# A change to a kernel

A Trainium2 kernel in Tile for eight cores. Each change is traced through the code before it is run; then its result is given, and at the end why.

## The inputs

From the reference program:

~~~python
D_MODEL = 1024
BATCH = 1
SEQ = 256
DEPTH = 2
GRID_W = 64
CTX_LEN = 256
EPS = 1e-6
CONV_CH = 512
CONV_WIDTH = 31
N_HEADS = 8
HEAD_DIM = 64
V_DIM = 2 * HEAD_DIM
QK_W = N_HEADS * 2 * HEAD_DIM
ATTN_W = N_HEADS * V_DIM
Q_BLOCK = 128
ROPE_BASE = 10000.0
POOL_CH = 512
POOL_WINDOWS = (2, 4, 8, 16)
POOL_GROUP = POOL_CH // len(POOL_WINDOWS)
N_BRANCH = 3
D_FF = -(-(8 * D_MODEL) // (3 * 256)) * 256
N_MOD = 6
COL_A = 0
COL_Q = COL_A + 2 * CONV_CH
COL_K = COL_Q + QK_W
COL_V = COL_K + QK_W
COL_P = COL_V + ATTN_W
COL_G = COL_P + POOL_CH
IN_W = COL_G + N_BRANCH * D_MODEL
kernel_name = "hybrid_conv_diffattn_pool_dit_block"
~~~

The reference program's inputs, by name, type and shape, before any split over the cores:

~~~text
x: bfloat16 [1, 256, 1024]
c: bfloat16 [1, 1024]
ctx: bfloat16 [1, 256, 1024]
c_ctx: bfloat16 [1024]
w_mod: bfloat16 [2, 1024, 6144]
b_mod: bfloat16 [2, 6144]
g_pre_mix: bfloat16 [2, 1024]
g_post_mix: bfloat16 [2, 1024]
w_in: bfloat16 [2, 1024, 7680]
b_gate: bfloat16 [2, 3072]
conv_w: bfloat16 [2, 31, 512]
conv_b: bfloat16 [2, 512]
conv_ln_g: bfloat16 [2, 512]
conv_ln_b: bfloat16 [2, 512]
w_conv_out: bfloat16 [2, 512, 1024]
lam_q1: bfloat16 [2, 64]
lam_k1: bfloat16 [2, 64]
lam_q2: bfloat16 [2, 64]
lam_k2: bfloat16 [2, 64]
subln_g: bfloat16 [2, 128]
w_attn_out: bfloat16 [2, 1024, 1024]
w_pool_group: bfloat16 [2, 4, 128, 128]
pool_scale: bfloat16 [2, 512]
w_pool_out: bfloat16 [2, 512, 1024]
w_out: bfloat16 [2, 1024, 1024]
g_pre_ffn: bfloat16 [2, 1024]
g_post_ffn: bfloat16 [2, 1024]
w_ffn_in: bfloat16 [2, 1024, 5632]
w_ffn_out: bfloat16 [2, 2816, 1024]
~~~

## The kernel

This version passes the check below. Parts that the changes do not touch are left out, as marked.

~~~python
import math
import numpy as np
import concourse.bass as bass
import concourse.tile as tile
from concourse import mybir
from concourse.masks import make_identity
BF = mybir.dt.bfloat16
F16 = mybir.dt.float16
F32 = mybir.dt.float32
ACT = mybir.ActivationFunctionType
ALU = mybir.AluOpType
AX = mybir.AxisListType
# ... lines 13 to 17 left out
def _rope_tables():
# ... lines 19 to 23 left out
    for p in range(128):
# ... lines 25 to 27 left out
        sg = -1.0 if j < 16 else 1.0
# ... lines 29 to 46 left out
def kernel(tc, ins, outs):
# ... lines 48 to 54 left out
    es = ExitStack()
    with es:
        es.enter_context(tc.manual_schedule(engines={mybir.EngineType.PE, mybir.EngineType.Activation, mybir.EngineType.DVE}))
# ... lines 58 to 60 left out
        sm = es.enter_context(tc.sbuf_pool(name="sm", bufs=3))
        psp = es.enter_context(tc.psum_pool(name="psp", bufs=8))
        def ps(name, shape=(128, 512), dt=F32):
            return psp.tile(list(shape), dt, name=name, tag="ps")
        def exch(dst, src, pattern, kind, stream, sizes=None):
            with tc.collective(replica_groups=GROUPS, shared_outs=[dst], sems=1, stream=stream) as cc:
                (r,) = cc.sems
                inc = cc.remote_dma_broadcast_einops(dst, src, remote_sem=r, sizes=sizes, **{kind: pattern})
                cc.wait_inc(r, inc, acquire=[dst])
# ... lines 70 to 81 left out
        W = [dict(), dict()]
        def win(l, key, cols):
            n = sum(c[1] for c in cols)
            t = wp.tile([128, 8, n], BF, name=f"w_{key}{l}")
            o = 0
            src = ins["w_in"][l].rearrange("(k p) c -> p k c", p=128)
            for base, n_ in cols:
                ld(t[:, :, o:o + n_], src[:, :, bass.ds(pid * n_ + base, n_)])
                o += n_
            W[l][key] = t
        def wmod_a(l):
            t = wp.tile([128, 8, 256], BF, name=f"wma{l}", tag="wma", bufs=1)
            ld(t[:], ins["w_mod"][l].rearrange("(k p) c -> p k c", p=128)[:, :, bass.ds(pid * 256, 256)])
            W[l]["ma"] = t
        def wmod_b(l):
            t = act.tile([128, 8, 512], BF, name=f"wmb{l}", tag="wmb", bufs=1)
# ... lines 98 to 100 left out
            W[l]["mb"] = t
        def wrest1(l):
            t = wp.tile([128, 4, 128], BF, name=f"w_yc{l}")
            ld(t[:], ins["w_pool_out"][l].rearrange("(g p) c -> p g c", p=128)[:, :, bass.ds(pid * 128, 128)])
            W[l]["yc"] = t
            t = wp.tile([128, 4, 128], BF, name=f"w_pg{l}")
            ld(t[:], ins["w_pool_group"][l].rearrange("g c d -> c g d"))
            W[l]["pg"] = t
            t = wp.tile([128, 4, 128], BF, name=f"w_ya{l}")
            ld(t[:], ins["w_conv_out"][l].rearrange("(q j) c -> q j c", j=4)[:, :, bass.ds(pid * 128, 128)])
            W[l]["ya"] = t
            t = wp.tile([128, 8, 128], BF, name=f"w_yb{l}")
            ld(t[:], ins["w_attn_out"][l].rearrange("(k p) c -> p k c", p=128)[:, :, bass.ds(pid * 128, 128)])
            W[l]["yb"] = t
            t = wp.tile([128, 1024], BF, name=f"w_o{l}")
            ld(t[:], ins["w_out"][l])
            W[l]["o"] = t
        def wffn(l):
            t = wp.tile([128, 2, 8, 352], BF, name=f"w_fi{l}")
            src = ins["w_ffn_in"][l].rearrange("(k p) c -> p k c", p=128)
            for kh in range(2):
                for h in range(2):
                    ld(t[:, h, 4 * kh:4 * kh + 4], src[:, 4 * kh:4 * kh + 4, bass.ds(pid * 352 + 2816 * h, 352)])
            W[l]["fi"] = t
            t = wp.tile([128, 3, 1024], BF, name=f"w_fo{l}")
            ld(t[:, 0:2], ins["w_ffn_out"][l][0:256, :].rearrange("(a p) c -> p a c", p=128))
            ld(t[0:96, 2], ins["w_ffn_out"][l][256:352, :])
            W[l]["fo"] = t
        def wgate(l):
            t = wp.tile([128, 3, 8, 128], BF, name=f"w_g{l}")
            src = ins["w_in"][l].rearrange("(k p) c -> p k c", p=128)
# ... lines 132 to 146 stand in the diff
            cw = ins["conv_w"][l]
            sl(t4[16 * l:16 * l + 15, :].rearrange("j (a c) -> j a c", a=2),
# ... lines 149 to 156 stand in the diff
        win(0, "glu", [(0, 64), (512, 64)])
        band = cst.tile([128, 2, 256], F16, name="band")
        sl(band[:], band_d[bass.ds(pid, 1), :, :, :].rearrange("o p a t -> p (o a) t"))
        lamr = cst.tile([128, 4, 2, 64], BF, name="lamr")
        for i, nm in enumerate(("lam_q1", "lam_k1", "lam_q2", "lam_k2")):
            sl(lamr[:, i], ins[nm][:, :].unsqueeze(0).to_broadcast([128, 2, 64]))
        t3 = cst.tile([64, 128], BF, name="t3")
        for i, nm in enumerate(("g_post_mix", "g_pre_ffn", "g_post_ffn")):
            sl(t3[16 * i:16 * i + 16, :], ins[nm].rearrange("l (k p) -> (l k) p", p=128))
        sl(t3[48:56, :], ins["pool_scale"].rearrange("l (k p) -> (l k) p", p=128))
# ... lines 167 to 169 left out
        for s, nm in (("x", "x"), ("c", "ctx")):
            xown_in[s] = act.tile([32, 1024], BF, name=f"xown_in_{s}", tag=f"za{s}", bufs=1)
            sl(xown_in[s][:], ins[nm][0][bass.ds(pid * 32, 32), :])
        lnp = cst.tile([128, 2, 2, 4], BF, name="lnp")
        for i, nm in enumerate(("conv_ln_g", "conv_ln_b")):
            sl(lnp[:, i], ins[nm].rearrange("l (q j) -> q l j", j=4))
# ... lines 176 to 179 left out
        wmod_a(1)
        wmod_b(1)
        win(1, "k", [(2048, 128)])
        win(1, "q", [(1024, 128)])
        win(1, "vp", [(3072, 128), (4096, 64)])
        win(1, "glu", [(0, 64), (512, 64)])
# ... lines 186 to 188 left out
        id16 = cst.tile([128, 128], F16, name="id16")
        make_identity(nc, id16[:])
        idb = cst.tile([128, 128], BF, name="idb")
        nc.vector.tensor_copy(idb[:], id16[:])
        id32 = cst.tile([128, 128], F32, name="id32")
        m2 = cst.tile([128, 64], F16, name="m2")
        perm = cst.tile([128, 128], F16, name="perm")
        def more_consts():
            nc.vector.tensor_copy(id32[:], id16[:])
            nc.vector.tensor_add(m2[:], id16[:, 0:64], id16[:, 64:128])
            pv, iv = (t[:].rearrange("p (a b c) -> p a b c", b=2, c=16) for t in (perm, id16))
            for b in range(2):
                nc.vector.tensor_copy(pv[:, :, b], iv[:, :, 1 - b])
        ones = cst.tile([128, 1], BF, name="ones")
# ... lines 203 to 207 left out
        upad = {}
        for s in "xc":
            upad[s] = cst.tile([128, 288], F16, name=f"upad_{s}")
            nc.gpsimd.memset(upad[s][:], 0.0)
        def rsqrt_cols(name, ss, n, scale, parts=128):
# ... lines 213 to 226 left out
        def mod_part(l, keys, stream):
            n = sum(W[l][key].shape[2] // 128 for key in keys)
            pt = ps(f"mod{keys[0]}{l}", (128, n, 2))
            o = 0
            offs = []
            for key in keys:
                nk_ = W[l][key].shape[2] // 128
                for j in range(nk_):
                    for k in range(8):
                        nc.tensor.matmul(pt[:, o + j], W[l][key][:, k, j * 128:(j + 1) * 128], sc[:, :, k], start=k == 0, stop=k == 7)
                offs.append((key, o, nk_))
                o += nk_
            snd = cst.tile([128, n, 2], F32, name=f"ms{keys[0]}{l}")
            nc.vector.tensor_copy(snd[:], pt[:])
            rcv = cst.tile([128, 8, n, 2], F32, name=f"mr{keys[0]}{l}")
            exch(rcv[:], snd[:], "R p j s -> S p R j s", "repeat", stream)
            for key, o_, nk_ in offs:
                modr[key, l] = rcv[:, :, o_:o_ + nk_]
# ... lines 245 to 249 left out
        bgh = cst.tile([128, 6], F32, name="bgh")
        cwT = cst.tile([128, 34], F32, name="cwT")
        lnh = cst.tile([128, 2, 2, 4], F32, name="lnh")
        lam_init = [0.8 - 0.6 * math.exp(-0.3 * l) for l in range(2)]
        nlam = cst.tile([128, 2], F32, name="nlam")
        def vec_first():
            pt = ps("bmTp", (128, 96), BF)
            nc.tensor.transpose(pt[:], t2[:], idb[0:96, 0:96])
            nc.vector.tensor_copy(bmT[:].rearrange("p l g -> p (l g)"), pt[:])
            pt = ps("vTp0", (128, 16), BF)
            nc.tensor.transpose(pt[:], t5[:], idb[0:16, 0:16])
            nc.vector.tensor_copy(vT[:, 0:16], pt[:])
        def vec_conv():
            pt = ps("cwTp", (128, 34), BF)
            nc.tensor.transpose(pt[:], t4[:], idb[0:34, 0:34])
            nc.vector.tensor_copy(cwT[:], pt[:])
        def vec_lam():
# ... lines 267 to 274 left out
            for l in range(2):
                nc.vector.tensor_scalar(out=nlam[:, l:l + 1], in0=nlam[:, l:l + 1], scalar1=-lam_init[l], scalar2=None, op0=ALU.add)
        def vec_rest():
            pt = ps("vTp", (128, 64), BF)
            nc.tensor.transpose(pt[:], t3[:], idb[0:64, 0:64])
            nc.vector.tensor_copy(vT[:, 16:80], pt[:])
            nc.vector.tensor_scalar(out=bgh[:], in0=vT[:, 74:80], scalar1=0.5, scalar2=None, op0=ALU.mult)
# ... lines 282 to 285 left out
        def own(s):
            pt = ps(f"xown_{s}", (128, 8, 32), BF)
            for k in range(8):
                nc.tensor.transpose(pt[:, k], xown_in[s][:, k * 128:(k + 1) * 128], idb[0:32, 0:32])
            xT[s] = cst.tile([128, 8, 32], F32, name=f"xT_{s}")
            nc.scalar.copy(xT[s][:], pt[:])
        D = {}
        PW = {}
        def prep_d(l):
            D[l] = wp.tile([128, 16, 64], F16, name=f"D{l}")
            nc.vector.tensor_tensor(D[l][:], m2[:].unsqueeze(1).to_broadcast([128, 16, 64]),
                                    cwT[:, 16 * l:16 * l + 16].unsqueeze(2).to_broadcast([128, 16, 64]), op=ALU.mult)
        def prep(l):
            pgT = wp.tile([128, 4, 128], BF, name=f"pgT{l}", tag="pgT", bufs=1)
            pt = ps(f"pgTp{l}", (128, 4, 128), BF)
            for g in range(4):
                nc.tensor.transpose(pt[:, g], W[l]["pg"][:, g], idb[:])
            nc.vector.tensor_copy(pgT[:], pt[:])
            ws = wp.tile([128, 4, 128], F16, name=f"wps{l}", tag="wps", bufs=1)
            nc.vector.tensor_tensor(ws[:], W[l]["yc"][:], pscale[:, l].unsqueeze(2).to_broadcast([128, 4, 128]), op=ALU.mult)
            pw = ps(f"pw{l}", (128, 4, 128))
            for g in range(4):
                gt = pgT[:, g].rearrange("p (q j) -> p j q", j=4)
                for j in range(4):
                    nc.tensor.matmul(pw[32 * g:32 * g + 32, j], gt[:, j], ws[:, g], start=True, stop=True,
                                     tile_position=(0, 32 * g))
            PW[l] = wp.tile([128, 4, 128], F16, name=f"PW{l}")
            nc.vector.tensor_copy(PW[l][:], pw[:])
        xhat = {}
        xss = {}
        def norm_a(s):
            ss = sm.tile([128, 2], F32, name=f"ss0{s}", tag="ss0")
            xss[s] = ss
            junk = act.tile([128, 1024], BF, name=f"junk{s}", tag="zn", bufs=1)
            nc.scalar.activation(junk[:], xin[s][:, 0], ACT.Square, accum_out=ss[:, 0:1])
            junk2 = act.tile([128, 1024], BF, name=f"junk2{s}", tag="zt", bufs=1)
            nc.vector.scalar_tensor_tensor(out=junk2[:], in0=xin[s][:, 1], scalar=1.0, in1=xin[s][:, 1], op0=ALU.mult, op1=ALU.mult, accum_out=ss[:, 1:2])
        def norm_b(s):
            r = rsqrt_cols(f"x0{s}", xss[s][:], 2, 1.0 / 1024)
            xhat[s] = act.tile([128, 2, 1024], F16, name=f"xhat{s}", tag=f"rs{s}", bufs=1)
# ... lines 326 to 339 stand in the diff
            nc.vector.tensor_tensor(m[:].rearrange("p (r j) s -> p r j s", j=2), modr["ma", l],
                                    bmT[:, l, 0:16].rearrange("p (r j) -> p r j", j=2).unsqueeze(3).to_broadcast([128, 8, 2, 2]), op=ALU.add)
            A = cst.tile([128, 2, 8], F32, name=f"A1_{l}")
            for i in range(2):
                nc.vector.scalar_tensor_tensor(out=A[:, i], in0=m[:, 8:16, i], scalar=1.0, in1=gain["pm"][:, l], op0=ALU.add, op1=ALU.mult)
            for i, s in enumerate("xc"):
                mod[l, s, "A1"] = A[:, i]
                mod[l, s, "B1"] = m[:, 0:8, i]
        def mod_fin_b(l):
            m = cst.tile([128, 32, 2], F32, name=f"mB{l}")
            nc.vector.tensor_tensor(m[:].rearrange("p (r j) s -> p r j s", j=4), modr["mb", l],
                                    bmT[:, l, 16:48].rearrange("p (r j) -> p r j", j=4).unsqueeze(3).to_broadcast([128, 8, 4, 2]), op=ALU.add)
            V = cst.tile([128, 2, 3, 8], F32, name=f"V{l}")
            for i, s in enumerate("xc"):
                nc.vector.tensor_tensor(V[:, i, 0], m[:, 0:8, i], gain["om"][:, l], op=ALU.mult)
                nc.vector.scalar_tensor_tensor(out=V[:, i, 1], in0=m[:, 16:24, i], scalar=1.0, in1=gain["pf"][:, l], op0=ALU.add, op1=ALU.mult)
                nc.vector.tensor_tensor(V[:, i, 2], m[:, 24:32, i], gain["of"][:, l], op=ALU.mult)
                mod[l, s, "G1"] = V[:, i, 0]
                mod[l, s, "A2"] = V[:, i, 1]
                mod[l, s, "G2"] = V[:, i, 2]
                mod[l, s, "B2"] = m[:, 8:16, i]
        hT = {}
        h0p = {}
        for s in "cx":
            hT[s] = act.tile([128, 8, 256], F16, name=f"h0{s}", tag=f"hT{s}", bufs=1)
            for k2 in range(4):
                pt = ps(f"h0p{s}{k2}", (128, 2, 256), F16)
                h0p[s, k2] = pt
                for kk in range(2):
                    k = 2 * k2 + kk
                    for t in range(2):
                        nc.tensor.transpose(pt[:, kk, t * 128:(t + 1) * 128], xhat[s][:, t, k * 128:(k + 1) * 128], id16[:])
        mod_fin_a(0)
        for s in "cx":
            for k in range(8):
                src = h0p[s, k // 2][:, k % 2]
                a_, b_ = mod[0, s, "A1"][:, k:k + 1], mod[0, s, "B1"][:, k:k + 1]
                if k % 2 == 0 and k < 6:
# ... lines 378 to 383 stand in the diff
        gt_ = {}
        CP = {}
        ZA = {}
        OG = {}
        def mm8(dst, w, h):
# ... lines 389 to 416 stand in the diff
                nc.vector.tensor_tensor(sh[:, h], p2[:], rope[:, 1, h], op=ALU.mult)
                nc.vector.tensor_add(dst, qk[:, h], sh[:, h])
        def st_q_ctx(l):
            p = ps(f"qc{l}", (128, 256))
# ... lines 421 to 447 stand in the diff
            st = ps(f"lnst{s}{l}", (128, 2, 2))
            for t in range(2):
                for j in range(4):
                    nc.tensor.matmul(st[:, 0, t:t + 1], CP[s][:, j, t * 128:(t + 1) * 128], ones16[:], start=j == 0, stop=j == 3)
# ... lines 452 to 457 stand in the diff
            nc.vector.scalar_tensor_tensor(out=mu2[:], in0=mu[:], scalar=-512.0, in1=mu[:], op0=ALU.mult, op1=ALU.mult)
            var = sm.tile([128, 2], F32, name=f"var{s}{l}", tag="var")
# ... lines 460 to 537 stand in the diff
            for b in range(4):
                p = ps(f"{nm}p{s}{l}{b}", (128, 2, 256))
                for kk in range(2):
                    mk(2 * b + kk, p[:, kk])
                if b % 2 == 0:
# ... lines 543 to 567 stand in the diff
            for k in range(8):
                nc.tensor.matmul(p, sq[:, k], ones[:], start=k == 0, stop=k == 7)
        def tok_bc(dst, r):
            nc.tensor.matmul(dst, r.to_broadcast([32, 128]), id32[0:32, 0:32], start=True, stop=True)
        def st_sx(name, s):
            sq = act.tile([128, 8, 32], BF, name=f"sqx{name}{s}", tag="sq", bufs=3)
            nc.scalar.activation(sq[:], xT[s][:], ACT.Square)
            p = ps(f"sx{name}{s}", (32, 1))
            colsum(p[:], sq)
            sx[s] = cst.tile([32, 1], F32, name=f"sx{name}{s}")
            nc.vector.tensor_copy(sx[s][:], p[:])
        def st_post(l, s, G, A, B, nm):
            y = ps(f"y{nm}{s}{l}", (128, 8, 32))
            for R in range(8):
                nc.tensor.matmul(y[:].rearrange("p k t -> p (k t)"), id16[:], RS[s][:, R].rearrange("p k t -> p (k t)"), start=R == 0, stop=R == 7)
            sq = act.tile([128, 8, 32], BF, name=f"sqy{nm}{s}{l}", tag="sq", bufs=3)
            nc.scalar.activation(sq[:], y[:], ACT.Square)
# ... lines 585 to 614 stand in the diff
            hT[s] = act.tile([128, 8, 256], F16, name=f"h{nm}{s}{l}", tag=f"hT{s}", bufs=1)
            exch(hT[s][:], snd[:], "R p k t -> S p k (R t)", "repeat", s)
            if (l, nm) != (1, "a"):
                st_sx(f"{nm}{l}", s)
        def st_ffn(l, s):
            a = act.tile([128, 3, 256], F16, name=f"fa{s}{l}", tag=f"fa{s}", bufs=1)
            for c in range(3):
                n = 128 if c < 2 else 96
                p = ps(f"f{s}{l}{c}", (128, 512))
                for h in range(2):
                    mm8(p[0:n, h * 256:(h + 1) * 256], lambda k: W[l]["fi"][:, h, k, c * 128:c * 128 + n], hT[s])
                th = act.tile([128, 256], F16, name=f"fth{s}{l}{c}", tag="fth", bufs=2)
                nc.scalar.activation(th[0:n], p[0:n, 0:256], ACT.Tanh, scale=0.5)
# ... lines 628 to 692 stand in the diff
            for k in range(4):
                nc.tensor.transpose(pt[:, k * 128:(k + 1) * 128], xT["x"][:, 4 * h + k], id32[:])
            if h == 0:
                nc.scalar.copy(snd[:, 0:512], pt[:])
            else:
                nc.vector.tensor_copy(snd[:, 512:1024], pt[:])
        fin = act.tile([128, 2, 1024], BF, name="fin", tag="hTc", bufs=1)
        exch(fin[:], snd[:], "R (t j) c -> S (R t) j c", "repeat", "x", sizes={"j": 2})
        nc.sync.dma_start(out=out[0].rearrange("(q j) c -> q j c", j=2), in_=fin[:])
~~~

## The check

Each version is built for the chip and then run in the instruction-level simulator with its race detector on. The run must end, and the outputs must be finite and agree with the reference within bounds. A version can fail by a data race, a semaphore race, a deadlock, NaN or inf, wrong values, a read of memory that it has not written, or a refusal by the build. The simulator fills memory that was never written with NaN and refuses most reads of bytes that still belong to an earlier tile. Tile gives a tile its slot at its first write; tiles of one tag take their slots in the order in which the code first writes them, while other ready work may be reordered; a deadlock over slots is found when the kernel is built. The race detector takes semaphore waits and drains, with what follows from them, as order. Queue order serves between TensorE's matmuls and transposes, except in the row-tile case below; on another engine it does not order a compute instruction's write after an earlier compute instruction's read, whatever the distance. It also counts as data races, when nothing orders them, two engines on one PSUM bank and 32-partition quadrant, reads included; two matmuls from different row tiles of one tiling mode into one bank and quadrant; and two Pool instructions in which different Q7 cores both read or both write the same 16 partitions, the cores being counted from each operand's start partition. A wait on an engine's compute instruction covers its earlier compute instructions. Most reads of SBUF or PSUM bytes last written under another tensor's name are refused, padding included.

## Change 1, to the kernel above

~~~diff
--- before.py
+++ after.py
@@ -132,15 +132,19 @@
             for i in range(3):
                 ld(t[:, i], src[:, :, bass.ds(pid * 128 + 4608 + 1024 * i, 128)])
             W[l]["g"] = t
-        wmod_a(0)
         xin = {}
-        for s, nm in (("c", "ctx"), ("x", "x")):
+        def load_x(s, nm):
             xin[s] = act.tile([128, 2, 1024], BF, name=f"xin_{s}", tag=f"rss{s}", bufs=1)
             nc.scalar.dma_start(out=xin[s][:], in_=ins[nm][0].rearrange("(t p) d -> p t d", p=128))
+        load_x("c", "ctx")
+        wmod_a(0)
+        load_x("x", "x")
+        win(0, "k", [(2048, 128)])
         t2 = cst.tile([96, 128], BF, name="t2")
         sl(t2[:], ins["b_mod"].rearrange("l (g p) -> (l g) p", p=128))
         t5 = cst.tile([16, 128], BF, name="t5")
         sl(t5[:], ins["g_pre_mix"].rearrange("l (k p) -> (l k) p", p=128))
+        win(0, "q", [(1024, 128)])
         t4 = cst.tile([34, 128], BF, name="t4")
         nc.gpsimd.memset(t4[:], 0.0)
         for l in range(2):
@@ -149,8 +153,6 @@
                cw[0:30, bass.ds(pid * 64, 64)].rearrange("(j a) c -> j a c", a=2))
             sl(t4[16 * l + 15:16 * l + 16, 0:64], cw[30:31, bass.ds(pid * 64, 64)])
         sl(t4[32:34, 0:64], ins["conv_b"][:, bass.ds(pid * 64, 64)])
-        win(0, "k", [(2048, 128)])
-        win(0, "q", [(1024, 128)])
         rope = cst.tile([128, 2, 512], F16, name="rope")
         sl(rope[:], rope_d[:, :, :])
         win(0, "vp", [(3072, 128), (4096, 64)])
@@ -326,14 +328,12 @@
             for t in range(2):
                 nc.vector.tensor_scalar(out=xhat[s][:, t], in0=xin[s][:, t], scalar1=r[:, t:t + 1], scalar2=None, op0=ALU.mult)
         norm_a("c")
+        more_consts()
+        norm_b("c")
+        norm_a("x")
         mod_part(0, ("ma",), "m")
-        norm_a("x")
-        norm_b("c")
         norm_b("x")
-        more_consts()
         vec_first()
-        vec_conv()
-        prep_d(0)
         mod = {}
         def mod_fin_a(l):
             m = cst.tile([128, 16, 2], F32, name=f"mA{l}")
@@ -378,6 +378,9 @@
                     nc.scalar.activation(hT[s][:, k], src, ACT.Identity, scale=a_, bias=b_)
                 else:
                     nc.vector.tensor_scalar(out=hT[s][:, k], in0=src, scalar1=a_, scalar2=b_, op0=ALU.mult, op1=ALU.add)
+        def run(g):
+            for _ in g:
+                pass
         kT = {}
         vp = {}
         qT = {}
@@ -389,28 +392,37 @@
             for k in range(8):
                 nc.tensor.matmul(dst, w(k), h[:, k], start=k == 0, stop=k == 7)
         def st_k_ctx(l):
-            kT[l] = act.tile([128, 512], F16, name=f"kT{l}", tag="kT", bufs=2)
-            vp[l] = act.tile([128, 4, 192], F16, name=f"vp{l}", tag="vp", bufs=2)
             p = ps(f"kc{l}", (128, 256))
             mm8(p[:], lambda k: W[l]["k"][:, k], hT["c"])
             nc.scalar.copy(kT[l][:, 0:256], p[:])
-        def st_vp(l, s):
+        def st_vp(l, s, on_act):
             off = 0 if s == "c" else 2
             n = 192 if (l == 0 or s == "x") else 128
             p = ps(f"vp{s}{l}", (128, 2, 192))
             for t in range(2):
                 for k in range(8):
                     nc.tensor.matmul(p[:, t, 0:n], hT[s][:, k, t * 128:(t + 1) * 128], W[l]["vp"][:, k, 0:n], start=k == 0, stop=k == 7)
-            nc.vector.tensor_copy(vp[l][:, off:off + 2, 0:n], p[:, :, 0:n])
-        def st_qk_x(l):
+            if on_act:
+                nc.scalar.copy(vp[l][:, off:off + 2, 0:n], p[:, :, 0:n])
+            else:
+                nc.vector.tensor_copy(vp[l][:, off:off + 2, 0:n], p[:, :, 0:n])
+        for l in range(2):
+            kT[l] = act.tile([128, 512], F16, name=f"kT{l}", tag="kT", bufs=2)
+            vp[l] = act.tile([128, 4, 192], F16, name=f"vp{l}", tag="vp", bufs=2)
+        QK = {}
+        def qk_mm(l):
             qk = act.tile([128, 512], F16, name=f"qk16{l}", tag="zq", bufs=1)
+            QK[l] = qk
+            for key, o in (("q", 0), ("k", 256)):
+                p = ps(f"{key}x{l}", (128, 256))
+                mm8(p[:], lambda k: W[l][key][:, k], hT["x"])
+                nc.scalar.copy(qk[:, o:o + 256], p[:])
+        def qk_rope(l):
+            qk = QK[l]
             sh = act.tile([128, 512], F16, name=f"qksh{l}", tag="bs", bufs=1)
             qT[l, "x"] = act.tile([128, 256], F16, name=f"qTx{l}", tag="qTx", bufs=1)
-            for key, o, dst in (("k", 256, kT[l][:, 256:512]), ("q", 0, qT[l, "x"][:])):
-                p = ps(f"{key}x{l}", (128, 256))
-                mm8(p[:], lambda k: W[l][key][:, k], hT["x"])
+            for key, o, dst in (("q", 0, qT[l, "x"][:]), ("k", 256, kT[l][:, 256:512])):
                 h = slice(o, o + 256)
-                nc.scalar.copy(qk[:, h], p[:])
                 p2 = ps(f"{key}x2{l}", (128, 256))
                 nc.tensor.matmul(p2[:], perm[:], qk[:, h], start=True, stop=True)
                 nc.vector.tensor_tensor(qk[:, h], qk[:, h], rope[:, 0, h], op=ALU.mult)
@@ -421,27 +433,34 @@
             mm8(p[:], lambda k: W[l]["q"][:, k], hT["c"])
             qT[l, "c"] = act.tile([128, 256], F16, name=f"qTc{l}", tag="qTc", bufs=1)
             nc.scalar.mul(qT[l, "c"][:], p[:], 0.125)
-        def st_conv_pool(l, s):
+        GL, CS, PO, P, E, S2 = {}, {}, {}, {}, {}, {}
+        def cv_glu(l, s):
             p = ps(f"glu{s}{l}", (128, 256))
             mm8(p[:], lambda k: W[l]["glu"][:, k], hT[s])
             th = act.tile([64, 256], F16, name=f"gth{s}{l}", tag="gth", bufs=2)
             nc.scalar.activation(th[:], p[64:128, :], ACT.Tanh, scale=0.5)
+            GL[s] = (p, th)
+        def cv_u(l, s):
+            p, th = GL[s]
             u = upad[s]
             nc.vector.scalar_tensor_tensor(out=u[0:64, 15:271], in0=th[:], scalar=1.0, in1=p[0:64, :], op0=ALU.add, op1=ALU.mult)
             nc.scalar.copy(u[64:128, 14:270], u[0:64, 15:271])
-            snd = act.tile([64, 2, 256], F16, name=f"cps{s}{l}", tag=f"cps{s}", bufs=1)
+        def cv_pool(l, s):
+            CS[s] = act.tile([64, 2, 256], F16, name=f"cps{s}{l}", tag=f"cps{s}", bufs=1)
             pp = ps(f"pool{s}{l}", (64, 256))
             off = 0 if s == "c" else 2
             for t in range(2):
                 nc.tensor.matmul(pp[:], vp[l][:, off + t, 128:192], band[:, t], start=t == 0, stop=t == 1)
-            nc.vector.tensor_copy(snd[:, 1], pp[:])
+            nc.vector.tensor_copy(CS[s][:, 1], pp[:])
+        def cv_conv(l, s):
             pc = ps(f"conv{s}{l}", (64, 256))
             for j in range(16):
-                nc.tensor.matmul(pc[:], D[l][:, j], u[:, 2 * j:2 * j + 256], start=j == 0, stop=j == 15)
-            nc.scalar.activation(snd[:, 0], pc[:], ACT.Identity, scale=0.5, bias=cwT[0:64, 32 + l:33 + l])
+                nc.tensor.matmul(pc[:], D[l][:, j], upad[s][:, 2 * j:2 * j + 256], start=j == 0, stop=j == 15)
+            nc.scalar.activation(CS[s][:, 0], pc[:], ACT.Identity, scale=0.5, bias=cwT[0:64, 32 + l:33 + l])
             CP[s] = act.tile([128, 4, 512], F16, name=f"cpr{s}{l}", tag=f"cpr{s}", bufs=1)
-            exch(CP[s][:], snd[:].rearrange("c b f -> c (b f)"), "R (p j) f -> S (R p) j f", "repeat", "cp" + s, sizes={"j": 4})
-        def st_ln(l, s):
+            exch(CP[s][:], CS[s][:].rearrange("c b f -> c (b f)"), "R (p j) f -> S (R p) j f", "repeat", "cp" + s, sizes={"j": 4})
+        LN = {}
+        def ln_stats(l, s):
             z = CP[s][:, :, 0:256]
             zq = act.tile([128, 4, 256], BF, name=f"zq{s}{l}", tag="zq", bufs=1)
             nc.scalar.activation(zq[:], z, ACT.Square)
@@ -452,6 +471,9 @@
             for t in range(2):
                 for j in range(4):
                     nc.tensor.matmul(st[:, 1, t:t + 1], zq[:, j, t * 128:(t + 1) * 128], ones[:], start=j == 0, stop=j == 3)
+            LN[s] = st
+        def ln_r(l, s):
+            st = LN[s]
             mu = sm.tile([128, 2], F32, name=f"mu{s}{l}", tag="mu")
             nc.vector.tensor_scalar(out=mu[:], in0=st[:, 0], scalar1=1.0 / 512, scalar2=None, op0=ALU.mult)
             mu2 = sm.tile([128, 2], F32, name=f"mu2{s}{l}", tag="mu2")
@@ -460,78 +482,93 @@
             nc.vector.tensor_add(var[:], mu2[:], st[:, 1])
             nc.vector.tensor_scalar(out=var[:], in0=var[:], scalar1=0.0, scalar2=None, op0=ALU.max)
             r = rsqrt_cols(f"ln{s}{l}", var[:], 2, 1.0 / 512)
-            mr = sm.tile([128, 2], F32, name=f"mr{s}{l}", tag="mr")
-            nc.vector.tensor_tensor(mr[:], mu[:], r[:], op=ALU.mult)
+            rm = sm.tile([128, 2, 2], F16, name=f"rm{s}{l}", tag="rm")
+            nc.vector.tensor_copy(rm[:, 0], r[:])
+            nc.vector.tensor_tensor(rm[:, 1], mu[:], r[:], op=ALU.mult)
             bc = ps(f"lnb{s}{l}", (128, 2, 256))
             for t in range(2):
-                nc.tensor.matmul(bc[:, 0, t * 128:(t + 1) * 128], r[:, t:t + 1].to_broadcast([128, 128]), id32[:], start=True, stop=True)
-                nc.tensor.matmul(bc[:, 1, t * 128:(t + 1) * 128], mr[:, t:t + 1].to_broadcast([128, 128]), id32[:], start=True, stop=True)
+                for a in range(2):
+                    nc.tensor.matmul(bc[:, a, t * 128:(t + 1) * 128], rm[:, a, t:t + 1].to_broadcast([128, 128]), id16[:], start=True, stop=True)
             bs = act.tile([128, 2, 256], F16, name=f"bs{s}{l}", tag="bs", bufs=1)
             nc.scalar.copy(bs[:], bc[:])
+            LN[s] = bs
+        def ln_apply(l, s):
+            z, bs = CP[s][:, :, 0:256], LN[s]
             zn = act.tile([128, 4, 256], F16, name=f"zn{s}{l}", tag="zn", bufs=1)
+            zt = act.tile([128, 4, 256], F16, name=f"zt{s}{l}", tag="zt", bufs=1)
+            ZA[s] = act.tile([128, 4, 256], F16, name=f"za{s}{l}", tag=f"za{s}", bufs=1)
             nc.vector.tensor_tensor(zn[:], z, bs[:, 0].unsqueeze(1).to_broadcast([128, 4, 256]), op=ALU.mult)
             nc.vector.tensor_tensor(zn[:], zn[:], bs[:, 1].unsqueeze(1).to_broadcast([128, 4, 256]), op=ALU.subtract)
             for j in range(4):
                 nc.vector.tensor_scalar(out=zn[:, j], in0=zn[:, j], scalar1=lnh[:, 0, l, j:j + 1], scalar2=lnh[:, 1, l, j:j + 1], op0=ALU.mult, op1=ALU.add)
-            zt = act.tile([128, 4, 256], F16, name=f"zt{s}{l}", tag="zt", bufs=1)
-            nc.scalar.activation(zt[:], zn[:], ACT.Tanh)
-            ZA[s] = act.tile([128, 4, 256], F16, name=f"za{s}{l}", tag=f"za{s}", bufs=1)
-            nc.vector.scalar_tensor_tensor(out=ZA[s][:], in0=zt[:], scalar=1.0, in1=zn[:], op0=ALU.add, op1=ALU.mult)
-        def st_attn(l, s):
-            T = 512 if s == "x" else 256
-            nk = T // 128
-            po = ps(f"o{s}{l}", (128, 2, 128))
-            P, E, S2 = {}, {}, {}
+                if j % 2:
+                    h = slice(j - 1, j + 1)
+                    nc.scalar.activation(zt[:, h], zn[:, h], ACT.Tanh)
+            for h in (slice(0, 2), slice(2, 4)):
+                nc.vector.scalar_tensor_tensor(out=ZA[s][:, h], in0=zt[:, h], scalar=1.0, in1=zn[:, h], op0=ALU.add, op1=ALU.mult)
+        def nkeys(s):
+            return 512 if s == "x" else 256
+        def at_S(l, s):
+            T = nkeys(s)
+            PO[s] = ps(f"o{s}{l}", (128, 2, 128))
             for qt in range(2):
+                S2[qt] = sm.tile([128, 2], F32, name=f"es{s}{l}{qt}", tag="es")
                 for i in range(2):
                     P[qt, i] = ps(f"S{s}{l}{qt}{i}", (128, T))
                     nc.tensor.matmul(P[qt, i][:], qT[l, s][64 * i:64 * i + 64, qt * 128:(qt + 1) * 128], kT[l][64 * i:64 * i + 64, 0:T], start=True, stop=True)
-            for qt in range(2):
-                S2[qt] = sm.tile([128, 2], F32, name=f"es{s}{l}{qt}", tag="es")
-                for i in range(2):
-                    nm = sm.tile([128, 1], F32, name=f"nm{s}{l}{qt}{i}", tag="nm", bufs=4)
-                    nc.vector.tensor_reduce(out=nm[:], in_=P[qt, i][:], op=ALU.max, axis=AX.X, negate=True)
-                    e = act.tile([128, 512], F16, name=f"E{s}{l}{qt}{i}", tag=f"E{i}", bufs=2)
-                    nc.scalar.activation(e[:, 0:T], P[qt, i][:], ACT.Exp, bias=nm[:], accum_out=S2[qt][:, i:i + 1])
-                    E[qt, i] = e
-            pt, aT = {}, {}
-            for qt in range(2):
-                rc = sm.tile([128, 2], F32, name=f"rc{s}{l}{qt}", tag="rc")
-                nc.vector.reciprocal(rc[:], S2[qt][:])
-                nc.vector.tensor_tensor(rc[:, 1:2], rc[:, 1:2], nlam[:, l:l + 1], op=ALU.mult)
-                e1 = E[qt, 1][:, 0:T]
-                nc.vector.tensor_scalar(out=e1, in0=e1, scalar1=rc[:, 1:2], scalar2=None, op0=ALU.mult)
-                a = act.tile([128, 512], F16, name=f"a{s}{l}{qt}", tag="a", bufs=2)
-                nc.vector.scalar_tensor_tensor(out=a[:, 0:T], in0=E[qt, 0][:, 0:T], scalar=rc[:, 0:1], in1=e1, op0=ALU.mult, op1=ALU.add)
-                pt[qt] = ps(f"aT{s}{l}{qt}", (128, nk, 128), F16)
-                for k in range(nk):
-                    nc.tensor.transpose(pt[qt][:, k], a[:, k * 128:(k + 1) * 128], id16[:])
-                aT[qt] = act.tile([128, 4, 128], F16, name=f"aTs{s}{l}{qt}", tag="aT", bufs=2)
-                nc.scalar.copy(aT[qt][:, 0:nk], pt[qt][:])
-            for qt in range(2):
-                for k in range(nk):
-                    nc.tensor.matmul(po[:, qt], aT[qt][:, k], vp[l][:, k, 0:128], start=k == 0, stop=k == nk - 1)
+        def at_exp(l, s, qt, i):
+            T = nkeys(s)
+            nm = sm.tile([128, 1], F32, name=f"nm{s}{l}{qt}{i}", tag="nm", bufs=4)
+            nc.vector.tensor_reduce(out=nm[:], in_=P[qt, i][:], op=ALU.max, axis=AX.X, negate=True)
+            e = act.tile([128, 512], F16, name=f"E{s}{l}{qt}{i}", tag=f"E{i}", bufs=2)
+            nc.scalar.activation(e[:, 0:T], P[qt, i][:], ACT.Exp, bias=nm[:], accum_out=S2[qt][:, i:i + 1])
+            E[qt, i] = e
+        AM, AT = {}, {}
+        def at_a(l, s, qt):
+            T = nkeys(s)
+            rc = sm.tile([128, 2], F32, name=f"rc{s}{l}{qt}", tag="rc")
+            nc.vector.reciprocal(rc[:], S2[qt][:])
+            nc.vector.tensor_tensor(rc[:, 1:2], rc[:, 1:2], nlam[:, l:l + 1], op=ALU.mult)
+            e1 = E[qt, 1][:, 0:T]
+            nc.vector.tensor_scalar(out=e1, in0=e1, scalar1=rc[:, 1:2], scalar2=None, op0=ALU.mult)
+            AM[qt] = act.tile([128, 512], F16, name=f"a{s}{l}{qt}", tag="a", bufs=2)
+            nc.vector.scalar_tensor_tensor(out=AM[qt][:, 0:T], in0=E[qt, 0][:, 0:T], scalar=rc[:, 0:1], in1=e1, op0=ALU.mult, op1=ALU.add)
+        def at_T(l, s, qt):
+            nk = nkeys(s) // 128
+            pt = ps(f"aT{s}{l}{qt}", (128, nk, 128), F16)
+            for k in range(nk):
+                nc.tensor.transpose(pt[:, k], AM[qt][:, k * 128:(k + 1) * 128], id16[:])
+            AT[qt] = act.tile([128, 4, 128], F16, name=f"aTs{s}{l}{qt}", tag="aT", bufs=2)
+            nc.scalar.copy(AT[qt][:, 0:nk], pt[:])
+        def at_av(l, s, qt):
+            nk = nkeys(s) // 128
+            for k in range(nk):
+                nc.tensor.matmul(PO[s][:, qt], AT[qt][:, k], vp[l][:, k, 0:128], start=k == 0, stop=k == nk - 1)
+        def at_fin(l, s):
+            po = PO[s]
             ss = sm.tile([128, 2], F32, name=f"oss{s}{l}", tag="oss")
             junk = act.tile([128, 128], F32, name=f"oj{s}{l}", tag="oj", bufs=1)
             for qt in range(2):
                 nc.scalar.activation(junk[:], po[:, qt], ACT.Square, accum_out=ss[:, qt:qt + 1])
             r = rsqrt_cols(f"o{s}{l}", ss[:], 2, 1.0 / 128)
             on = act.tile([128, 2, 128], F16, name=f"on{s}{l}", tag="on", bufs=1)
+            for qt in range(2):
+                nc.vector.tensor_scalar(out=on[:, qt], in0=po[:, qt], scalar1=r[:, qt:qt + 1], scalar2=None, op0=ALU.mult)
+            return on
+        def at_send(l, s, on):
             pt = ps(f"oT{s}{l}", (128, 256), F16)
             for qt in range(2):
-                nc.vector.tensor_scalar(out=on[:, qt], in0=po[:, qt], scalar1=r[:, qt:qt + 1], scalar2=None, op0=ALU.mult)
                 nc.tensor.transpose(pt[:, qt * 128:(qt + 1) * 128], on[:, qt], id16[:])
             snd = act.tile([128, 256], F16, name=f"os{s}{l}", tag=f"os{s}", bufs=1)
             nc.scalar.activation(snd[:], pt[:], ACT.Copy, scale=subg[:, l:l + 1])
             OG[s] = act.tile([128, 8, 256], F16, name=f"og{s}{l}", tag=f"og{s}", bufs=1)
             exch(OG[s][:], snd[:], "R p f -> S p R f", "repeat", s)
-        def st_gates(l, s):
-            g = act.tile([128, 3, 256], F16, name=f"g{s}{l}", tag=f"g{s}", bufs=1)
-            for i in range(3):
-                p = ps(f"gp{s}{l}{i}", (128, 256))
-                mm8(p[:], lambda k: W[l]["g"][:, i, k], hT[s])
-                nc.scalar.activation(g[:, i], p[:], ACT.Tanh, scale=0.5, bias=bgh[:, 3 * l + i:3 * l + i + 1])
-            gt_[s] = g
+        def st_gate(l, s, i):
+            if i == 0:
+                gt_[s] = act.tile([128, 3, 256], F16, name=f"g{s}{l}", tag=f"g{s}", bufs=1)
+            p = ps(f"gp{s}{l}{i}", (128, 256))
+            mm8(p[:], lambda k: W[l]["g"][:, i, k], hT[s])
+            nc.scalar.activation(gt_[s][:, i], p[:], ACT.Tanh, scale=0.5, bias=bgh[:, 3 * l + i:3 * l + i + 1])
         RS = {}
         def rs_out(l, s, nm, mk):
             snd = act.tile([128, 8, 256], F16, name=f"{nm}s{s}{l}", tag=f"rss{s}", bufs=1)
@@ -543,25 +580,31 @@
                     nc.scalar.mul(snd[:, 2 * b:2 * b + 2], p[:], 0.5)
                 else:
                     nc.vector.tensor_scalar(out=snd[:, 2 * b:2 * b + 2], in0=p[:], scalar1=0.5, scalar2=None, op0=ALU.mult)
+                if b < 3:
+                    yield
             RS[s] = act.tile([128, 8, 8, 32], F16, name=f"{nm}r{s}{l}", tag=f"rs{s}", bufs=1)
             exch(RS[s][:], snd[:], "R p k (S t) -> S p R k t", "rearrange", s, sizes={"t": 32})
-        def st_merge(l, s):
+        M = {}
+        def merge_a(l, s):
             pa = ps(f"ya{s}{l}", (128, 512))
             for j in range(4):
                 nc.tensor.matmul(pa[:, 0:256], W[l]["ya"][:, j], ZA[s][:, j], start=j == 0, stop=j == 3)
             for j in range(4):
                 nc.tensor.matmul(pa[:, 256:512], PW[l][:, j], CP[s][:, j, 256:512], start=j == 0, stop=j == 3)
-            pb = ps(f"yb{s}{l}", (128, 256))
-            for k in range(8):
-                nc.tensor.matmul(pb[:], W[l]["yb"][:, k], OG[s][:, k], start=k == 0, stop=k == 7)
             g = gt_[s]
             m = act.tile([128, 3, 256], F16, name=f"m{s}{l}", tag=f"m{s}", bufs=1)
             nc.vector.scalar_tensor_tensor(out=m[:, 0], in0=g[:, 0], scalar=1.0, in1=pa[:, 0:256], op0=ALU.add, op1=ALU.mult)
             nc.vector.scalar_tensor_tensor(out=m[:, 2], in0=g[:, 2], scalar=1.0, in1=pa[:, 256:512], op0=ALU.add, op1=ALU.mult)
             nc.vector.tensor_add(m[:, 0], m[:, 0], m[:, 2])
-            nc.vector.scalar_tensor_tensor(out=m[:, 1], in0=g[:, 1], scalar=1.0, in1=pb[:], op0=ALU.add, op1=ALU.mult)
+            M[s] = m
+        def merge_b(l, s):
+            pb = ps(f"yb{s}{l}", (128, 256))
+            for k in range(8):
+                nc.tensor.matmul(pb[:], W[l]["yb"][:, k], OG[s][:, k], start=k == 0, stop=k == 7)
+            m = M[s]
+            nc.vector.scalar_tensor_tensor(out=m[:, 1], in0=gt_[s][:, 1], scalar=1.0, in1=pb[:], op0=ALU.add, op1=ALU.mult)
             nc.vector.tensor_add(m[:, 0], m[:, 0], m[:, 1])
-            rs_out(l, s, "mo", lambda k, d: nc.tensor.matmul(d, W[l]["o"][:, k * 128:(k + 1) * 128], m[:, 0], start=True, stop=True))
+            run(rs_out(l, s, "mo", lambda k, d: nc.tensor.matmul(d, W[l]["o"][:, k * 128:(k + 1) * 128], m[:, 0], start=True, stop=True)))
         def bct(v):
             return v.unsqueeze(2).to_broadcast([128, 8, 32])
         def colsum(p, sq):
@@ -585,30 +628,36 @@
             yg = act.tile([128, 8, 32], F32, name=f"yg{nm}{s}{l}", tag=f"yg{s}", bufs=1)
             nc.vector.tensor_tensor(yg[:], y[:], bct(G), op=ALU.mult)
             p = ps(f"cs{nm}{s}{l}", (32, 4))
+            if A is not None:
+                xy = act.tile([128, 8, 32], BF, name=f"xy{nm}{s}{l}", tag=f"xy{s}", bufs=1)
+                sg = act.tile([128, 8, 32], BF, name=f"sqg{nm}{s}{l}", tag="sq", bufs=3)
+                nc.scalar.activation(sg[:], yg[:], ACT.Square)
+            yield
             colsum(p[:, 0:1], sq)
             r1 = rsqrt_cols(f"y{nm}{s}{l}", p[:, 0:1], 1, 1.0 / 1024, parts=32)
             rb = ps(f"rb{nm}{s}{l}", (128, 2, 32))
-            tok_bc(rb[:, 0], r1[0:32, 0:1])
             if A is not None:
-                sg = act.tile([128, 8, 32], BF, name=f"sqg{nm}{s}{l}", tag="sq", bufs=3)
-                nc.scalar.activation(sg[:], yg[:], ACT.Square)
-                xy = act.tile([128, 8, 32], BF, name=f"xy{nm}{s}{l}", tag=f"xy{s}", bufs=1)
                 nc.vector.scalar_tensor_tensor(out=xy[:], in0=xT[s][:], scalar=2.0, in1=yg[:], op0=ALU.mult, op1=ALU.mult)
                 colsum(p[:, 1:2], xy)
                 colsum(p[:, 2:3], sg)
+                yield
+                tok_bc(rb[:, 0], r1[0:32, 0:1])
                 v = sm.tile([32, 2], F32, name=f"v3{nm}{s}{l}", tag="v3")
                 nc.vector.tensor_copy(v[:, 0:1], p[:, 1:2])
                 nc.vector.scalar_tensor_tensor(out=v[:, 1:2], in0=p[:, 2:3], scalar=r1[0:32, 0:1], in1=v[:, 0:1], op0=ALU.mult, op1=ALU.add)
                 nc.vector.scalar_tensor_tensor(out=v[:, 1:2], in0=v[:, 1:2], scalar=r1[0:32, 0:1], in1=sx[s][:], op0=ALU.mult, op1=ALU.add)
                 nc.vector.tensor_scalar(out=v[:, 1:2], in0=v[:, 1:2], scalar1=0.0, scalar2=None, op0=ALU.max)
                 r2 = rsqrt_cols(f"x{nm}{s}{l}", v[:, 1:2], 1, 1.0 / 1024, parts=32)
-                tok_bc(rb[:, 1], r2[0:32, 0:1])
+            else:
+                tok_bc(rb[:, 0], r1[0:32, 0:1])
             nc.vector.tensor_tensor(yg[:], yg[:], rb[:, 0].unsqueeze(1).to_broadcast([128, 8, 32]), op=ALU.mult)
             nc.vector.tensor_add(xT[s][:], xT[s][:], yg[:])
             if A is None:
                 return
             xa = act.tile([128, 8, 32], F32, name=f"xa{nm}{s}{l}", tag=f"xa{s}", bufs=1)
             nc.vector.tensor_tensor(xa[:], xT[s][:], bct(A), op=ALU.mult)
+            yield
+            tok_bc(rb[:, 1], r2[0:32, 0:1])
             nc.vector.tensor_tensor(xa[:], xa[:], rb[:, 1].unsqueeze(1).to_broadcast([128, 8, 32]), op=ALU.mult)
             snd = act.tile([128, 8, 32], F16, name=f"hs{nm}{s}{l}", tag=f"hs{s}", bufs=1)
             nc.vector.tensor_tensor(snd[:], xa[:], bct(B), op=ALU.add)
@@ -628,65 +677,140 @@
                 gg = act.tile([128, 256], F32, name=f"fg{s}{l}{c}", tag="fg", bufs=2)
                 nc.vector.scalar_tensor_tensor(out=gg[0:n], in0=th[0:n], scalar=1.0, in1=p[0:n, 0:256], op0=ALU.add, op1=ALU.mult)
                 nc.vector.tensor_tensor(a[0:n, c], gg[0:n], p[0:n, 256:512], op=ALU.mult)
+                yield
             def mk(k, d):
                 for c in range(3):
                     n = 128 if c < 2 else 96
                     nc.tensor.matmul(d, W[l]["fo"][0:n, c, k * 128:(k + 1) * 128], a[0:n, c], start=c == 0, stop=c == 2)
-            rs_out(l, s, "fo", mk)
+            yield from rs_out(l, s, "fo", mk)
         def post(l, s, nm):
             if nm == "a":
-                st_post(l, s, mod[l, s, "G1"], mod[l, s, "A2"], mod[l, s, "B2"], "a")
+                return st_post(l, s, mod[l, s, "G1"], mod[l, s, "A2"], mod[l, s, "B2"], "a")
             elif l == 0:
-                st_post(l, s, mod[0, s, "G2"], mod[1, s, "A1"], mod[1, s, "B1"], "b")
-            else:
-                st_post(l, s, mod[1, s, "G2"], None, None, "b")
+                return st_post(l, s, mod[0, s, "G2"], mod[1, s, "A1"], mod[1, s, "B1"], "b")
+            return st_post(l, s, mod[1, s, "G2"], None, None, "b")
+        def step(g, n=1):
+            for _ in range(n):
+                next(g, None)
         st_k_ctx(0)
-        st_qk_x(0)
-        st_vp(0, "c")
-        st_vp(0, "x")
+        qk_mm(0)
+        vec_conv()
+        prep_d(0)
+        st_vp(0, "c", True)
+        qk_rope(0)
+        at_S(0, "x")
+        at_exp(0, "x", 0, 0)
+        at_exp(0, "x", 0, 1)
+        st_vp(0, "x", False)
+        cv_glu(0, "x")
+        at_exp(0, "x", 1, 0)
+        cv_u(0, "x")
+        at_exp(0, "x", 1, 1)
         vec_lam()
-        st_conv_pool(0, "x")
+        cv_glu(0, "c")
+        at_a(0, "x", 0)
+        cv_u(0, "c")
+        cv_pool(0, "x")
+        cv_conv(0, "x")
+        at_T(0, "x", 0)
+        at_a(0, "x", 1)
+        cv_pool(0, "c")
+        cv_conv(0, "c")
+        at_av(0, "x", 0)
+        at_T(0, "x", 1)
+        st_q_ctx(0)
+        at_av(0, "x", 1)
         vec_rest()
+        on = at_fin(0, "x")
+        st_gate(0, "x", 0)
+        st_gate(0, "x", 1)
+        at_send(0, "x", on)
+        at_S(0, "c")
         nc.vector.tensor_scalar(out=lnh[:], in0=lnp[:], scalar1=0.5, scalar2=None, op0=ALU.mult)
-        st_attn(0, "x")
-        st_conv_pool(0, "c")
-        st_q_ctx(0)
-        st_gates(0, "x")
+        for qt in range(2):
+            for i in range(2):
+                at_exp(0, "c", qt, i)
+        st_gate(0, "x", 2)
+        at_a(0, "c", 0)
+        st_gate(0, "c", 0)
+        at_T(0, "c", 0)
+        at_a(0, "c", 1)
+        st_gate(0, "c", 1)
+        at_av(0, "c", 0)
+        at_T(0, "c", 1)
+        ln_stats(0, "x")
+        at_av(0, "c", 1)
+        on = at_fin(0, "c")
+        ln_r(0, "x")
+        st_gate(0, "c", 2)
+        at_send(0, "c", on)
+        ln_apply(0, "x")
+        mod_part(0, ("mb",), "m")
+        prep(0)
+        ln_stats(0, "c")
+        merge_a(0, "x")
+        ln_r(0, "c")
+        merge_b(0, "x")
+        ln_apply(0, "c")
         for s in "xc":
             own(s)
             st_sx("0", s)
-        st_attn(0, "c")
-        st_gates(0, "c")
-        mod_part(0, ("mb",), "m")
-        st_ln(0, "x")
-        prep(0)
-        st_merge(0, "x")
-        st_ln(0, "c")
         mod_fin_b(0)
-        st_merge(0, "c")
-        post(0, "x", "a")
+        merge_a(0, "c")
+        merge_b(0, "c")
+        run(post(0, "x", "a"))
         mod_part(1, ("ma", "mb"), "m")
-        post(0, "c", "a")
-        st_ffn(0, "x")
+        run(post(0, "c", "a"))
+        run(st_ffn(0, "x"))
         mod_fin_a(1)
         mod_fin_b(1)
-        st_ffn(0, "c")
+        fc = st_ffn(0, "c")
+        step(fc, 3)
+        px = post(0, "x", "b")
+        step(px)
+        step(fc, 2)
+        step(px)
+        run(fc)
+        run(px)
         prep_d(1)
         prep(1)
-        post(0, "x", "b")
-        post(0, "c", "b")
+        qk_mm(1)
+        qk_rope(1)
+        st_vp(1, "x", False)
+        cv_glu(1, "x")
+        cv_u(1, "x")
+        cv_pool(1, "x")
+        cv_conv(1, "x")
+        pc = post(0, "c", "b")
+        step(pc)
+        st_gate(1, "x", 0)
+        step(pc)
+        st_gate(1, "x", 1)
+        step(pc)
+        st_gate(1, "x", 2)
+        run(pc)
         st_k_ctx(1)
-        st_qk_x(1)
-        st_vp(1, "x")
-        st_vp(1, "c")
-        st_conv_pool(1, "x")
-        st_attn(1, "x")
-        st_gates(1, "x")
-        st_ln(1, "x")
-        st_merge(1, "x")
-        post(1, "x", "a")
-        st_ffn(1, "x")
-        post(1, "x", "b")
+        at_S(1, "x")
+        st_vp(1, "c", True)
+        for qt in range(2):
+            for i in range(2):
+                at_exp(1, "x", qt, i)
+        ln_stats(1, "x")
+        at_a(1, "x", 0)
+        at_T(1, "x", 0)
+        at_a(1, "x", 1)
+        at_av(1, "x", 0)
+        at_T(1, "x", 1)
+        at_av(1, "x", 1)
+        ln_r(1, "x")
+        on = at_fin(1, "x")
+        at_send(1, "x", on)
+        ln_apply(1, "x")
+        merge_a(1, "x")
+        merge_b(1, "x")
+        run(post(1, "x", "a"))
+        run(st_ffn(1, "x"))
+        run(post(1, "x", "b"))
         snd = act.tile([32, 1024], BF, name="osnd", tag="zt", bufs=1)
         for h in range(2):
             pt = ps(f"fin{h}", (32, 512))
~~~

### Trace

1. The diff, hunk by hunk.
   - Loads: `load_x` replaces the loop over `xin` (tag `rss{s}`). `win(0, "k")` and `win(0, "q")` move earlier. Slices and shapes are unchanged.
   - Norms: `more_consts`, `norm_b("c")` and `norm_a("x")` are reordered around `mod_part(0, ("ma",))`. `vec_conv` and `prep_d(0)` move later.
   - `kT`/`vp` (bufs=2) are now created in one loop. `st_qk_x` splits into `qk_mm` and `qk_rope` (tags `zq`, `bs`).
   - `st_vp` gains an ACT path. `st_conv_pool` splits into `cv_glu`, `cv_u`, `cv_pool` and `cv_conv` (`gth`, `cps{s}`, `cpr{s}`).
   - `st_ln` splits into `ln_stats`, `ln_r` and `ln_apply` (new tag `rm`; tags `bs`, `zn`, `zt`, `za{s}`).
   - `st_attn` splits into `at_*` pieces sharing the dicts `P`, `E`, `S2`, `AM`, `AT`, `PO`. Gates become `st_gate`, and the merge becomes `merge_a`/`merge_b`.
   - `rs_out`, `st_post` and `st_ffn` become generators.
   - The main sequence is rewritten; among the moves, `own(s)` and `st_sx` shift.

2. Loads and constants. `id32`, `m2` and `perm` are written in `more_consts`, which is now called before `norm_b("c")`. `prep_d(0)` reads `m2` and `cwT`; it follows both `more_consts` and `vec_conv`. `nlam` is written in `vec_lam` before the first `at_a(0, "x", 0)`, and `bgh` in `vec_rest` before `st_gate(0, "x", 0)`. `lnh` is written before `ln_apply(0, "x")`. Each of these writers precedes its first reader.

3. `zq` and `bs`, both bufs=1. For `zq` the first-write order is `qk160` in `qk_mm(0)`, last read in `qk_rope(0)`; then `zqx0`, `zqc0`, `qk161` and `zqx1`. For `bs` it is `qksh0`, then `bsx0` (written in `ln_r(0, "x")`, last read in `ln_apply(0, "x")`), then `bsc0` in the later `ln_r(0, "c")`, then `qksh1`, then `bsx1`. Each old tile's last access stands in the code before the next tile's first write, so neither tag blocks.

4. PSUM, tag `ps`, eight slots. `PO[s] = ps(...)` in `at_S` takes no slot there: its first write is in `at_av`. After the eight `h0p` tiles, `kc0` takes a slot freed by the `hT["c"]` evacuation. At `at_S(0, "x")` four S tiles are live. The calls `at_exp` 0,0 and 0,1 free two before `vpx0` and `gluxx`-style tiles enter, so live tiles stay at about four or five. During the ctx attention four S tiles coexist with a gate tile. `LN[s] = st` holds one slot from `ln_stats(0, "x")` through `at_av(0, "c", 1)`, `at_fin` and `ln_r`, beside `PO["c"]`. No wait for an eighth slot arises.

5. Attention dicts shared between streams. `S2` comes from `sm` with bufs=3, tag `es`. The x tiles are last read in `at_a(0, "x", 1)`, which stands before `at_S(0, "c")` and `at_exp(0, "c", ...)`. `E{i}`, `a` and `aT` have two buffers each. The third `aT` (c, qt 0) is written after `at_av(0, "x", 0)` has read the first. No stale key is read.

6. `rm`, F16 `[128, 2, 2]`. The matmul takes `rm[:, a, t:t + 1].to_broadcast([128, 128])` against `id16`. For a = 0, t = 1 the output column n is `rm[n, 0, 1]`, the wanted row. Both operands are F16 in SBUF and the output is F32 in one bank. Each group is a single matmul with `start=True`; by the PSUM page of the Trainium skill that clears bits of the bank and not the data, so columns written earlier survive. `bs` was already F16, so range is not newly limited and rounding is slight.

7. Generators. `step(fc, 3)` reaches the third yield of the FFN loop. `step(px)` runs to the first yield of `st_post`. `step(fc, 2)` does `rs_out` b = 0 and 1. `step(px)` does the column sums; `run(fc)` finishes b = 2 and 3 and the exchange. `px` touches `hT["x"]` and `RS["x"]`, while `fc` touches `hT["c"]` and `RS["c"]`. Tag `sq` (bufs=3) holds `sqy` and `sqg` over the interleave, and two live tiles fit. `rb` is first written after the second yield. This part closes.

8. Tag `za{s}`, bufs=1. Unchanged lines load residual rows into it: `xown_in[s] = act.tile([32, 1024], BF, name=f"xown_in_{s}", tag=f"za{s}", bufs=1)`, followed by `sl(xown_in[s][:], ...)`. The only printed reader is `own(s)`: `nc.tensor.transpose(pt[:, k], xown_in[s][:, k * 128:(k + 1) * 128], idb[0:32, 0:32])`. The same tag holds `ZA[s] = act.tile([128, 4, 256], F16, name=f"za{s}{l}", tag=f"za{s}", bufs=1)`, first written in `ln_apply` by `nc.vector.scalar_tensor_tensor(out=ZA[s][:, h], ...)`. Does `own(s)` still precede that write?

9. Before the change, `own("x")` and `own("c")` ran in the loop ahead of `st_attn(0, "c")`, hence ahead of `st_ln(0, "x")`; the slot was released in time. The new sequence is `ln_apply(0, "x")`, `mod_part(0, ("mb",), "m")`, `prep(0)`, `ln_stats(0, "c")`, `merge_a(0, "x")`, `ln_r(0, "c")`, `merge_b(0, "x")`, `ln_apply(0, "c")`, and only then `for s in "xc": own(s)`. So `ZA["x"]` wants slot `zax` while `xown_in_x` still has eight PE reads ahead of it in the code.

10. Can the scheduler lift `own("x")` ahead? The kernel enters `tc.manual_schedule(engines={PE, Activation, DVE})`, which by its name and argument keeps those three engines in code order. On PE, `merge_a(0, "x")` stands before `own("x")`, and its matmuls read `ZA[s][:, j]`. The cycle is then:
    - the DVE write of `ZA["x"]` waits for the release of `xown_in_x`;
    - that release waits for the PE transposes in `own("x")`;
    - those stand on PE behind the `merge_a(0, "x")` matmuls;
    - those matmuls wait for the DVE write of `ZA["x"]`.

    Nothing in the cycle depends on timing. With one buffer there is no second slot.

11. Does the slot get taken another way? The write claims the slot at first write, not at `tile()`, and that first write is in `ln_apply`. The tile is not released while a recorded reader remains. Thus the old bytes are not overwritten (no wrong values or stale read); the write is blocked. Tag `zac` has the same inversion in the code order: `ln_apply(0, "c")` writes `ZA["c"]` before `own("c")`.

12. Remaining places. The order of exchanges within each of the streams `x`, `c`, `cpx`, `cpc` and `m` is as before. `vp[1]` is first written by `st_vp(1, "x", False)`, and `cv_pool(1, "x")` reads blocks 2 and 3, columns 128:192, which that call fills. `kT[1]` is whole before `at_S(1, "x")`. No earlier refusal is seen.

13. Weighing: the `za{s}` inversion is certain on every schedule and is met while slots are assigned at build, before any value is computed. No other fault was found. The forecast is a deadlock over the single `zax` slot between the DVE write of `ZA["x"]` and the later PE reads of `xown_in["x"]`.

Verdict before the run: it deadlocks (chance of passing: 3 in 100).

### Result

The version deadlocked.

~~~text
concourse.bass_interp.DeadlockException: Deadlock detected!
Tile zax0_847 (needed by I-856, InstTensorScalarPtr from kernel.py::508) is waiting for a slot of tag 'zax' of pool 'act' (bufs=1); all of that tag's slots are held by xown_in_x_159.
If the tiles on a line above must be live at the same time, raise bufs= for their tag or give some of them another tag.
Core 0, ins I-857, InstTensorScalarPtr from kernel.py::508 deadlocked waiting for instruction I-856, InstTensorScalarPtr from kernel.py::508 to start in instruction I-857
Core 0, ins I-892, InstTensorCopy from kernel.py::242 deadlocked waiting for instruction I-857, InstTensorScalarPtr from kernel.py::508 to start in instruction I-892
Core 0, ins I-896, InstRemoteDMABroadcastHostgenTriggerAnt from kernel.py::68 deadlocked waiting for instruction I-892, InstTensorCopy from kernel.py::242 to complete in instruction I-896
Core 0, ins I-897, InstRemoteWaitInc from kernel.py::69 deadlocked waiting for instruction I-896, InstRemoteDMABroadcastHostgenTriggerAnt from kernel.py::68 to complete in instruction I-897
Core 0, ins I-904, InstTensorCopy from kernel.py::305 deadlocked waiting for instruction I-892, InstTensorCopy from kernel.py::242 to start in instruction I-904
Core 0, ins I-906, InstTensorTensor from kernel.py::307 deadlocked waiting for instruction I-904, InstTensorCopy from kernel.py::305 to start in instruction I-906
Core 0, ins I-908, InstMatmult from kernel.py::312 deadlocked waiting for instruction I-906, InstTensorTensor from kernel.py::307 to complete in instruction I-908
Core 0, ins I-908, InstMatmult from kernel.py::312 deadlocked waiting for instruction I-904, InstTensorCopy from kernel.py::305 to complete in instruction I-908
Core 0, ins I-909, InstMatmult from kernel.py::312 deadlocked waiting for instruction I-906, InstTensorTensor from kernel.py::307 to complete in instruction I-909
Core 0, ins I-909, InstMatmult from kernels/til
~~~

## Trying a fix

Steps 8 to 11 found it: `zax0_847`, first written by I-856 in `ln_apply(0, "x")`, waits for `xown_in_x_159`, whose reader `own("x")` stands later. A repair must put both `own` calls before that write; moving their loop there also undoes the inversion on `zac` and keeps bufs=1.

~~~diff
--- before.py
+++ after.py
@@ -745,4 +745,7 @@
         st_gate(0, "c", 2)
         at_send(0, "c", on)
+        for s in "xc":
+            own(s)
+            st_sx("0", s)
         ln_apply(0, "x")
         mod_part(0, ("mb",), "m")
@@ -753,7 +756,4 @@
         merge_b(0, "x")
         ln_apply(0, "c")
-        for s in "xc":
-            own(s)
-            st_sx("0", s)
         mod_fin_b(0)
         merge_a(0, "c")
~~~

The transposes in `own` need only `xown_in`, `idb` and a free PSUM slot, so both `zax` and `zac` are released before `ZA` is written. `at_send(0, "c", on)` has already read out its bank, and each new PSUM tile is copied out at once. Two `sq` tiles fit three buffers. The first fault may hide another in the later interleaving or the left-out `rsqrt_cols`, but recounting the printed tags shows no second inversion. Chance of passing: 85 in 100.

The patched version passed the check.

The run confirms that placing the `own`/`st_sx` loop before `ln_apply(0, "x")` lets the whole version build and pass; the patched version was not run on a chip. The patch cures the fault and adds no buffer. The try's "must put both `own` calls before that write" is stricter than the fault requires: with the tags and bufs=1 kept, `own("x")` has to stand before the PE work that is held by the blocked write, such as the first matmuls of `prep(0)` in the message, and `own("c")` before the PE work that the write of `ZA["c"]` would hold in the same way. No such later place was run. It gives up only the change's late place for that loop; the rest of the new order stays. `zac` was moved in the same edit, so that half was not tested alone. The printed code shows no other place to mend.

## Why change 1 failed

A tag with `bufs=1` has one slot, taken at a tile's first write and freed after the last access to the tile that held it. Under a manual schedule that access must therefore not stand, in its own engine's order, behind the next tile's first write or behind work that waits for that write, whether through data or through the code order of another engine. The rule comes from how slots are given, and the message shows its effect. Before the change, the `own`/`st_sx` loop stood ahead of `st_attn(0, "c")` and `st_ln(0, "x")`, which kept both streams in that order.

On a chip. The build stops while the instructions are being ordered, so no program exists and nothing reaches a chip.

The trace in hindsight. The forecast was right. Step 9 decided it, by setting the new position of `own(s)` against the old one; steps 8 and 11 supply the shared tag and the first write. One sentence of step 4 does not hold: it has `at_exp` 0,0 and 0,1 free two slots before `vpx0` and the `glux0` tile enter, but the printed PE work of `st_vp(0, "x")` and `cv_glu(0, "x")` reads nothing that `at_exp` writes, so those tiles can enter while all four S tiles are live. The step's last sentence, that no wait for a slot arises, is then not shown: the eight `h0p` tiles already fill the tag before `kc0`, and PE may run ahead again after `at_S`. That the PSUM tag does not deadlock is shown by the patched version.

Step 10 closes the cycle through `merge_a(0, "x")`. That link exists in the code, but the message shows PE matmuls held sooner, in `prep(0)`, by DVE work that stands behind the blocked write.

Step 10's reading of `manual_schedule` rested on "by its name and argument"; the chain of DVE waits in the message agrees with code order on that engine. Step 11's doubt is settled: the write waits rather than overwriting the held bytes. The same inversion in the code order on tag `zac` was not run in isolation. The patched version, which moves only this loop, settles that no other fault in the change fails the check.

To carry over. When calls are reordered under a manual schedule, list the tiles of each `bufs=1` tag, including load buffers with another name, and check that no reader of the old tile stands, on its own engine, behind the next tile's first write or behind work that waits for it, directly or through another engine's order. Placing every reader before that write in the code is a simple way to keep this, but on another engine a later place can also be sound.
